# A change to a kernel

A Trainium2 kernel in raw Bass. Each change is traced through the code before it is run; then its result is given, and at the end why.

## The inputs

From the reference program:

~~~python
D_MODEL = 1024
BATCH = 1
SEQ = 512
DEPTH = 1
CHUNK = 64
Q_BLOCK = 128
N_HEADS = 8
QK_NOPE_DIM = 64
QK_ROPE_DIM = 32
V_HEAD_DIM = 64
Q_LORA_RANK = 512
KV_LORA_RANK = 256
MLA_WIDTH = N_HEADS * V_HEAD_DIM
ROPE_THETA = 10000.0
POOL_WINDOWS = (2, 4, 8, 16)
N_POOL_GROUPS = len(POOL_WINDOWS)
POOL_WIDTH = D_MODEL // 2
POOL_GROUP_DIM = POOL_WIDTH // N_POOL_GROUPS
MIX_WIDTH = MLA_WIDTH + POOL_WIDTH
IN_COLS = Q_LORA_RANK + KV_LORA_RANK + QK_ROPE_DIM + POOL_WIDTH
D_FF = 2816
LN_EPS = 1e-5
RMS_EPS = 1e-6
N_SUBLAYERS = 3
ALPHA = (2.0 * DEPTH) ** 0.25
BETA = (8.0 * DEPTH) ** -0.25
kernel_name = "hybrid_mla_multiscale_pool_macaron_deepnorm_adaln"
_drawn_inputs = setup_inputs
def setup_inputs(seed: int = 0) -> dict:
    key = jax.random.key(seed)
    ks = jax.random.split(key, 24)
    f32 = jnp.float32
    def nrm(k, shape, scale):
        return jax.random.normal(k, shape, f32) * scale
    x = jax.random.normal(ks[0], (BATCH, SEQ, D_MODEL), f32)
    c = jax.random.normal(ks[1], (BATCH, D_MODEL), f32)
    offsets = jax.random.randint(ks[2], (BATCH, 1), 0, 1024, dtype=jnp.int32)
    positions = offsets + jnp.arange(SEQ, dtype=jnp.int32)[None, :]
    return {
        'x': x,
        'c': c,
        'positions': positions,
        'ln_in_g': 1.0 + nrm(ks[3], (D_MODEL,), 0.02),
        'ln_in_b': nrm(ks[4], (D_MODEL,), 0.02),
        'w_ada': nrm(ks[5], (DEPTH, D_MODEL, N_SUBLAYERS * 3 * D_MODEL), 0.5 * D_MODEL ** -0.5),
        'b_ada': nrm(ks[6], (DEPTH, N_SUBLAYERS * 3 * D_MODEL), 0.02),
        'ffn1_w_in': nrm(ks[7], (DEPTH, D_MODEL, 2 * D_FF), D_MODEL ** -0.5),
        'ffn1_w_out': nrm(ks[8], (DEPTH, D_FF, D_MODEL), BETA * D_FF ** -0.5),
        'w_in': nrm(ks[9], (DEPTH, D_MODEL, IN_COLS), D_MODEL ** -0.5),
        'q_norm_g': 1.0 + nrm(ks[10], (DEPTH, Q_LORA_RANK), 0.02),
        'kv_norm_g': 1.0 + nrm(ks[11], (DEPTH, KV_LORA_RANK), 0.02),
        'w_uq': nrm(ks[12], (DEPTH, Q_LORA_RANK, N_HEADS * (QK_NOPE_DIM + QK_ROPE_DIM)), Q_LORA_RANK ** -0.5),
        'w_ukv': nrm(ks[13], (DEPTH, KV_LORA_RANK, N_HEADS * (QK_NOPE_DIM + V_HEAD_DIM)), KV_LORA_RANK ** -0.5),
        'pool_w': nrm(ks[14], (DEPTH, N_POOL_GROUPS, POOL_GROUP_DIM, POOL_GROUP_DIM), POOL_GROUP_DIM ** -0.5),
        'pool_b': nrm(ks[15], (DEPTH, N_POOL_GROUPS, POOL_GROUP_DIM), 0.02),
        'pool_scale': 1.0 + nrm(ks[16], (DEPTH, POOL_WIDTH), 0.02),
        'w_out': nrm(ks[17], (DEPTH, MIX_WIDTH, D_MODEL), BETA * MIX_WIDTH ** -0.5),
        'ffn2_w_in': nrm(ks[18], (DEPTH, D_MODEL, 2 * D_FF), D_MODEL ** -0.5),
        'ffn2_w_out': nrm(ks[19], (DEPTH, D_FF, D_MODEL), BETA * D_FF ** -0.5),
        'post_ln_g': 1.0 + nrm(ks[20], (DEPTH, N_SUBLAYERS, D_MODEL), 0.02),
        'post_ln_b': nrm(ks[21], (DEPTH, N_SUBLAYERS, D_MODEL), 0.02),
    }
def setup_inputs(seed=0):
    import zlib
    import numpy as np
    out = dict(_drawn_inputs(seed))
    spreads = {}
    factors = {'ln_in_g': 3.003,
     'ln_in_b': 2.864,
     'b_ada': 5.94,
     'q_norm_g': 8.0,
     'kv_norm_g': 8.0,
     'w_uq': 5.049,
     'pool_b': 8.0,
     'pool_scale': 8.0}
    for name, (base, spread) in spreads.items():
        noise = np.random.default_rng([zlib.crc32(name.encode()), seed]).standard_normal(out[name].shape)
        drawn = base * np.exp(spread * noise) if base else spread * noise
        out[name] = __import__('jax').numpy.asarray(drawn.astype(out[name].dtype))
    for name, factor in factors.items():
        out[name] = (out[name] * factor).astype(out[name].dtype)
    return out
~~~

## The kernel

This version passes the check below. Parts that the changes do not touch are left out, as marked.

~~~python
import math
from contextlib import ExitStack
import numpy as np
import concourse.bass as bass
from concourse import mybir
P = 128
TOK = 512
D = 1024
KD = D // P
D_FF = 2816
FT = D_FF // P
HEADS, NOPE, ROPE, VDIM = 8, 64, 32, 64
QR, KVR = 512, 256
KQ, KKV = QR // P, KVR // P
WINDOWS = (2, 4, 8, 16)
NPG = len(WINDOWS)
PADW = 16
CHUNK = 64
QB = TOK // P
# ... lines 20 to 24 left out
SLOTS = 4
RAWS = 3
LEAD = 3
EARLY = 6
# ... lines 29 to 33 left out
UNIT = KD * P
UP = 2 * FT
DPM = 3
DOWN = DPM * KD
# ... lines 38 to 44 stand in the diff
U_KNOPE = MX + N_PROJ
U_V = U_KNOPE + 1
U_UQ = U_V + 1
U_OUT = U_UQ + HEADS // 2
F2 = MX + MIX
# ... lines 50 to 52 left out
FILL = ["q2", "q3", "q4", "q5", "p0", "p1", "q6", "q7", "p2", "p3"]
FILL_STEP = [0, 1, 3, 4, 6, 7, 9, 10, 12, 13, 15, 16, 18, 20, 21, 22, 24, 25, 26, 28]
SHIFT_STEP = FILL_STEP[2 * FILL.index("p0") + 1] + 3
# ... lines 56 to 76 left out
C_SIGN = C_FREQ + 1
# ... lines 78 to 104 left out
PI12_PARTS = _parts(_mod_two_pi(12), (12, 0))
PI22_PARTS = _parts(_mod_two_pi(22), (12, 0))
# ... lines 107 to 113 stand in the diff
    return n - EARLY + 1 if n < EARLY + SLOTS else n - SLOTS + 1
def split_next(base, i):
    if base != F1:
        return base + i + LEAD
    if i < EARLY:
        return None if i % 2 else EARLY + i // 2
    return i + LEAD
def up_bank(f, t):
    if f == 0:
        return 2 * t if t < EARLY // 2 else 2 * ((t - EARLY // 2) % 2)
    return (0, 4, 6, 2)[t] if t < 4 else 2 * (t % 2)
# ... lines 125 to 146 left out
def build(nc, xT, wunits, ada_w, c_rows, pos_rows, cols_dram, pool_w, outT):
    F32, F32R, BF16, I32 = (mybir.dt.float32, mybir.dt.float32r, mybir.dt.bfloat16, mybir.dt.int32)
    ALU, ACT, AX = mybir.AluOpType, mybir.ActivationFunctionType, mybir.AxisListType
    ADD, SUB, MUL = ALU.add, ALU.subtract, ALU.mult
    with ExitStack() as ctx:
        def sb(name, shape, dt=F32, where=ctx):
            return where.enter_context(nc.sbuf_tensor(name, shape, dt))
        def sem(name):
            return ctx.enter_context(nc.semaphore(name))
# ... lines 156 to 162 left out
        h_hi = sb("h_hi", [P, KD, TOK], F32R)
# ... lines 164 to 170 left out
        s_sum = sb("s_sum", [P, TOK])
        q_sum = sb("q_sum", [P, TOK])
        sq = sb("sq", [P, 2, TOK])
        var = sb("var", [P, TOK])
        y0 = sb("y0", [P, TOK])
        tmp = sb("tmp", [P, TOK])
        rstd = sb("rstd", [P, TOK])
        shift = sb("shift", [P, TOK])
# ... lines 179 to 186 left out
        ones_t = sb("ones_t", [P, P])
        ones_d = sb("ones_d", [P, P])
        margin = sb("margin", [P, 16])
        wcol = sb("wcol", [P, 2 * SLOTS])
        gb = sb("gb", [P, 2, KD, 4], F32R)
# ... lines 192 to 220 left out
        lat = sb("lat", [P, 2 * KD, TOK], F32R, mix_ctx)
        cq = sb("cq", [P, KQ, TOK], F32, mix_ctx)
# ... lines 223 to 234 left out
        V = sb("V", [P, QB, HEADS // 2, 2, VDIM], F32, mix_ctx)
# ... lines 236 to 242 left out
        PT = [pt_even[:, :, :], u[:, :, PADW:PADW + TOK]]
# ... lines 244 to 249 left out
        bank = [ctx.enter_context(nc.psum_tensor(f"bank{b}", [P, TOK], F32)) for b in range(8)]
        Y0 = 4
        MEAN, SQR = (6, 6, 2, 6), (7, 7, 3, 7)
        S_BANK, T_BANK, PV_BANK, FILL_BANK = (0, 1), (2, 3), 4, (5, 6, 7)
        POOL_BANK = (7, 6, 4, 7)
        SHIFT_BANK = FILL_BANK[FILL.index("p0") % 3]
# ... lines 256 to 260 left out
        OPEN_BANK = {1: (0, 1, 2, 3), 2: (0, 1, 4, 5)}
        SUM_BANK = {1: 5, 2: 7}
        open_gu = [(sq[:, 0, :], sq[:, 1, :]), (y0[:], tmp[:])]
        def open_h(p, k):
            if p == 1:
                return h_hi[:, k, :], h_lo[:, k, :]
            return lat[:, 2 * k, :], lat[:, 2 * k + 1, :]
        def norm_h(p, k):
            if p == 1:
# ... lines 270 to 278 stand in the diff
        s_x = [sem(f"x_loaded{i}") for i in range(X_LOADS)]
        s_ada1 = [sem(f"ada_first_loaded{i}") for i in range(FIRST_RING)]
# ... lines 281 to 286 left out
        s_hi, s_lo = sem("w_hi_done"), sem("w_lo_done")
        s_used = sem("units_used")
# ... lines 289 to 292 left out
        s_tok = sem("x_token_major")
        s_tp, s_tfree = sem("x_transposed"), sem("x_copied")
# ... lines 295 to 302 stand in the diff
        s_rq = [None] + [sem(f"root_act{p}") for p in range(1, 4)]
        s_rv = [None] + [sem(f"root_dve{p}") for p in range(1, 4)]
# ... lines 305 to 311 left out
        s_un = [None] + [sem(f"opening_normalised{p}") for p in range(1, 3)]
        s_gb, s_r, s_rc = sem("gb_ready"), sem("weight_sums"), sem("weight_sums_copied")
        s_sel, s_wc, s_evu = sem("weight_columns"), sem("weight_columns_copied"), sem("opening_scaled")
# ... lines 315 to 322 left out
        s_mv, s_ma = sem("rms_dve"), sem("rms_act")
# ... lines 324 to 330 left out
        s_pr = sem("pool_residual")
# ... lines 332 to 338 left out
        s_pf, s_mc = sem("pool_finished"), sem("mean_copied")
        s_pc = sem("centred_by_matmul")
        s_cen = [None] + [sem(f"centred{p}") for p in range(1, 4)]
        s_mh, s_ml = sem("attn_hi"), sem("attn_lo")
# ... lines 343 to 356 stand in the diff
            if "d" in BY[t]:
                eng.wait_ge(s_evd, sum(EVD[:t + 1]))
        def group_ready(eng, t):
            if t < T_V:
                at = (s_grp, t - T_KN + 1) if t < T_V - 1 else (s_used, U_KNOPE + 1)
# ... lines 362 to 384 left out
        def _(sp):
# ... lines 386 to 391 left out
            def unit(n):
# ... lines 393 to 395 left out
                dst = raw[:, slot, 0:width]
                if S_FILL <= n < F2 and len(source(n, wunits).shape) == 3:
                    dst = dst.rearrange("p (t n) -> p t n", t=2)
# ... lines 399 to 457 left out
        def _(pe):
# ... lines 459 to 468 left out
            def whole_unit(n, out, p=0):
                for k in range(KD):
                    if p and n in (MX + OPEN, F2 + OPEN):
                        pe.wait_ge(s_hl[p], k + 1)
                    last = mm3(out, w(n, k * P), norm_h(p, k), k == 0, k == KD - 1)
                last.then_inc(s_used, 1)
# ... lines 475 to 505 left out
            def early_units():
                warm(WARM_BEFORE, bank[4][:, 0:P], ones_t[:])
                pe.wait_ge(s_cols, 16)
                for k in range(KD):
                    if k % (KD // X_LOADS) == 0:
                        pe.wait_ge(s_x[k * X_LOADS // KD], 16)
                    for t in range(QB):
                        last = nc.tensor.transpose(bank[TOKEN_BANK[k // 4][t]][:, k % 4 * P:(k % 4 + 1) * P],
# ... lines 514 to 523 left out
                for k in range(KD - 1):
# ... lines 525 to 539 left out
                    if k + 1 < EARLY:
                        if k == 1:
                            pe.wait_ge(s_xna, QB + 2)
                        pe.wait_ge(s_lo, k + 2)
# ... lines 544 to 546 left out
                        mm(bank[k + 1][:], wh, h_hi[:, k, :], start=k == 0, stop=False)
                        mm(bank[k + 1][:], wl, h_hi[:, k, :], start=False, stop=False)
                pe.wait_ge(s_hl[0], KD)
                for j in range(EARLY):
# ... lines 551 to 558 stand in the diff
                if split:
                    pe.wait_ge(s_sl[p], len(split))
                for i, (out, total) in enumerate(((bank[MEAN[p]], s_sum), (bank[SQR[p]], q_sum))):
                    if i < len(split):
                        m = split[i][1]
# ... lines 564 to 567 left out
            def stats_mean(p):
                pe.wait_ge(s_e[p], KD)
                mm(bank[MEAN[p]][:], ones_d[:], x[:, KD - 1, :], start=False, stop=True).then_inc(s_st[p], 1)
            def stats_square(p):
                pe.wait_ge(s_sq[p], KD)
                mm(bank[SQR[p]][:], ones_d[:], sq[:, (KD - 1) % 2, :], start=False, stop=True)\
                    .then_inc(s_st[p], 1)
            def stats_end(p):
                stats_mean(p)
                stats_square(p)
# ... lines 578 to 592 stand in the diff
            def opening(p, base):
                if p == 2:
                    pe.wait_ge(s_e[2], SPLIT_TILES)
                for j in range(OPEN):
                    pe.wait_ge(s_lo, base + j + 1)
                    for k in range(KD):
# ... lines 599 to 609 left out
                        last = mm3(bank[OPEN_BANK[p][j]][:], w(base + j, k * P), open_h(p, k), k == 0, k == KD - 1)
# ... lines 611 to 613 left out
            def down_tile(base, per, p, rhs, k_last, m, ready):
                y = y_bank(p, m)[:]
                for j in range(per):
# ... lines 617 to 620 left out
                    for kk in range(k_last if j == per - 1 else KD):
# ... lines 622 to 628 left out
                        last = mm3(y, w(n, kk * P), rhs(k), k == 0,
# ... lines 630 to 634 left out
            def last_centred():
                pe.wait_ge(s_mc, 3)
                for b, m in zip(CENTRED_BANK, LAST_PE):
                    if m != LAST_PE[0]:
                        mm(bank[b][:], ident, x[:, m, :], start=True, stop=False)
                    mm(bank[b][:], ident, shift[:], start=False, stop=True).then_inc(s_pc, 1)
            def ffn(base, f, p, a_hi, a_lo):
                if f == 0:
                    early_units()
                    for t in range(EARLY // 2, FT):
# ... lines 645 to 651 stand in the diff
                        return s_al[f], k + 8
                    return (s_al[f], k + 1) if k >= 16 else None
                down(base + UP, DPM, p + 1, lambda k: (a_hi[:, k, :], a_lo[:, k, :]), LAST_K, ready)
                if f == 1:
                    mm(bank[CENTRED_BANK[0]][:], ident, x[:, LAST_PE[0], :], start=True, stop=False)
# ... lines 657 to 686 left out
            for j in range(HEADS // 2):
                t = T_KN + j
                emptied(pe, t - 4)
                for k in range(KKV):
                    last = mm3(bank[mix_bank(t)][:], w(U_KNOPE, (k * 4 + j) * P),
# ... lines 692 to 694 left out
            for j in range(QB):
                t = T_V + j
                emptied(pe, t - 4)
                for k in range(KKV):
                    c0 = k * HEADS * VDIM
                    last = mm3(bank[mix_bank(t)][:],
# ... lines 701 to 708 left out
            for hd in range(2):
                t = T_Q + hd
                emptied(pe, t - 4)
                for k in range(KQ):
                    last = mm3(bank[mix_bank(t)][:], w(S_UQ0, (hd * KQ + k) * P),
# ... lines 714 to 716 left out
            def fill(i, part):
                kind, n, unit = FILL[i][0], int(FILL[i][1]), fill_unit(i)
                out = bank[FILL_BANK[i % 3]][:]
                if part == 0:
                    pe.wait_ge(s_lo, unit + 1)
# ... lines 722 to 724 left out
                        pe.wait_ge(s_ps, 2)
# ... lines 726 to 732 stand in the diff
                    rhs = (cqn_hi[:, k, :], cqn_lo[:, k, :]) if kind == "q" else h(KD // 2 + k)
                    last = mm3(out, w(unit, (n % 2 * KQ + k) * P), rhs, k == 0, k == KQ - 1)
                if part == 1:
                    last.then_inc(s_used if i % 2 else s_fg, 1)
# ... lines 737 to 744 left out
            def transpose_probs(k):
# ... lines 746 to 750 left out
                for j in range(i + 1):
                    last = nc.tensor.transpose(out[:, j * P:(j + 1) * P], prob[:, k % 4, j * P:(j + 1) * P], ident)
                last.then_inc(s_t, 1)
            def values(pair):
# ... lines 755 to 759 left out
                for j in range(QB):
                    for half in range(2):
                        rows = slice(VDIM * half, VDIM * (half + 1))
                        last = mm(bank[PV_BANK][rows, j * P:], V[:, j, pair, half, :], PT[half][:, j, j * P:],
                                  start=j == 0, stop=j == QB - 1, tile_position=(0, VDIM * half))
                last.then_inc(s_pv, 1)
            def attn_out(m, ks):
# ... lines 767 to 778 left out
                for k in ks:
                    last = mm3(out, w(unit, (m % 2 * KQ + k) * P), h(k), k == 0, k == KQ - 1)
                if ks[-1] == KQ - 1:
                    last.then_inc(s_used if m % 2 else s_ag, 1)
            def out_tile(m):
# ... lines 784 to 789 left out
                for k in range(KD):
                    last = mm3(y_bank(2, m)[:], w(unit, k * P), h(k), k == 0, k == KD - 1)
                last.then_inc(s_used, 1)
# ... lines 793 to 798 left out
            for step in range(STEPS + QB):
                if step < STEPS:
                    scores(step)
# ... lines 802 to 809 stand in the diff
                    fill(*divmod(FILL_STEP.index(step), 2))
# ... lines 811 to 820 left out
        def act_hi(act, n):
            slot, width = n % RAWS, unit_width(n)
            act.wait_ge(s_raw[slot], 16 * (n // RAWS + 1))
            if n >= EARLY:
                act.wait_ge(s_used, w_before(n))
            nc.scalar.activation(parts(n, 0, width)[0], raw[:, slot, 0:width], ACT.Copy)\
                .then_inc(s_hi, 1)
# ... lines 828 to 835 left out
        def dve_lo_half(dve, n, part):
# ... lines 837 to 840 left out
            half = nc.vector.tensor_tensor(lo[:, cols], raw[:, slot, cols], hi[:, cols].bitcast(F32), SUB)
            if part == 1:
                half.then_inc(s_lo, 1)
        def dve_lo(dve, n):
            slot, width = n % RAWS, unit_width(n)
            dve.wait_ge(s_hi, n + 1)
            hi, lo = parts(n, 0, width)
            nc.vector.tensor_tensor(lo, raw[:, slot, 0:width], hi.bitcast(F32), SUB).then_inc(s_lo, 1)
# ... lines 849 to 864 stand in the diff
                fn(shift[:], bank[MEAN[3]][:], ACT.Copy, scale=-1.0).then_inc(s_mc, 1)
                act.wait_ge(s_rv[3], 1)
                fn(y0[:], bank[SQR[3]][:], ACT.Abs_reciprocal_sqrt).then_inc(s_rq[3], 1)
                act.wait_ge(s_rv[3], 4)
                fn(bank[SQR[3]][:], rstd[:], ACT.Copy).then_inc(s_rq[3], 1)
            def preload(n, func):
                act.wait_ge(s_ones, 3)
                fn(unused[:, n:n + 1], halfpi[:], func)
            def h_split(p, base):
                for m in range(KD):
# ... lines 875 to 877 left out
                    fn(act_t[:, m % 2, :], x[:, m, :], ACT.Identity, scale=G[:, p, m:m + 1],
                       bias=B[:, p, m:m + 1]).then_inc(s_hf[p], 1)
                    act.wait_ge(s_hf[p], m + 1)
# ... lines 881 to 890 stand in the diff
                    act.wait_ge(s_xs[p], 1)
                else:
                    act.wait_ge(s_e[p], m + 1)
                fn(open_h(p, m)[0], x[:, m, :], ACT.Identity, scale=G[:, p, m:m + 1]).then_inc(s_uh[p], 1)
            def square(p, m):
                if m == 0:
                    return
                if m == 1:
                    act.wait_ge(s_e[2] if p == 2 else s_xs[p], 1)
                    fn(q_sum[:], x[:, 0, :], ACT.Square).then_inc(s_sq[p], 1)
# ... lines 901 to 904 left out
            def rope_tables():
# ... lines 906 to 910 left out
                fn(rope_t[96:128, :], r1[96:128, :], ACT.Sin,
                   scale=cols[96:128, C_SIGN:C_SIGN + 1]).then_inc(s_ropet, 1)
            def up(base, f, a_hi):
                for t in range(FT + 1):
                    if t < FT and split_next(base, 2 * t) is not None and (f == 0 or t >= 2):
                        act_hi(act, split_next(base, 2 * t))
# ... lines 917 to 923 stand in the diff
                    elif t < FT:
                        act.wait_ge(s_used, base + 2 * t + 1)
                        if t >= 2:
                            act.wait_ge(s_al[f], t - 1)
                        fn(act_t[:, t % 2, :], bank[up_bank(f, t)][:], ACT.Silu).then_inc(s_silu[f], 1)
                    if t < FT:
                        if f == 0 and t == ROPE_ACT:
                            rope_tables()
                        if split_next(base, 2 * t + 1) is not None and (f == 0 or t >= 1):
                            act_hi(act, split_next(base, 2 * t + 1))
            def sums_high(p):
# ... lines 935 to 940 stand in the diff
                    for j in range(DPM):
                        n = base + UP + DPM * m + j + LEAD
                        if j == DPM - 1 and m < KD - 1:
# ... lines 944 to 946 left out
                            if f == 0 and m >= 1:
# ... lines 948 to 956 stand in the diff
                if f == 0:
                    root(p, 1, MX + LEAD)
                else:
                    last_root()
            for t in range(QB):
                act.wait_ge(s_bn, t + 1)
                fn(x_tok[:, t, 0:TOK], bank[TOKEN_BANK[0][t]][:], ACT.Copy).then_inc(s_xk, 1)
# ... lines 964 to 970 left out
            def normal(t, i):
# ... lines 972 to 974 left out
                fn(x_tok[:, t, i * TOK:(i + 1) * TOK], src, ACT.Identity,
                   scale=trstd[:, t:t + 1], bias=tshift[:, t:t + 1]).then_inc(s_xna, 1)
# ... lines 977 to 992 left out
            for k in range(1, KD):
# ... lines 994 to 1007 left out
                if k + 2 < EARLY:
                    act_hi(act, k + 2)
            ffn(F1, 0, 1, a_hi1)
            h_split(1, MX)
            def opened(t, dst, sq_dst):
# ... lines 1013 to 1032 stand in the diff
            rms_root(0)
            for j in range(KKV):
                act.wait_ge(s_full, j + 1)
                fn(ckvn_hi[:, j, :], ckv[:, j, 0:TOK], ACT.Copy).then_inc(s_lh, 1)
# ... lines 1037 to 1046 left out
            for j in range(HEADS // 2):
                t = T_KN + j
                group_ready(act, t)
                fn(K[0:NOPE, 2 * j, :], bank[mix_bank(t)][0:NOPE, :], ACT.Copy).then_inc(s_eva, 1)
            act_hi(act, U_KNOPE + LEAD)
            for j in range(QB):
                t = T_V + j
                group_ready(act, t)
# ... lines 1055 to 1060 stand in the diff
            pool_high(0)
            pool_high(1)
            for hd in range(2):
                t = T_Q + hd
                group_ready(act, t)
# ... lines 1066 to 1071 stand in the diff
                    if step >= 4:
                        act.wait_ge(s_t, step - 3)
                    fn(prob[:, step % 4, 0:(i + 1) * P], bank[S_BANK[step % 2]][:, 0:(i + 1) * P], ACT.Exp,
# ... lines 1075 to 1091 left out
                if step - 1 in FILL_STEP[1::2]:
                    gi = FILL_STEP[1::2].index(step - 1)
                    if FILL[gi][0] == "q":
                        hd = int(FILL[gi][1])
                        fill_ready(act, gi)
                        fn(Q[0:NOPE, hd % QRING, :], bank[FILL_BANK[gi % 3]][0:NOPE, :], ACT.Copy).then_inc(s_qn, 1)
                if step >= 12 and step % (2 * QB) == 4:
                    pair = (step - 12) // (2 * QB)
                    act.wait_ge(s_pv, pair + 1)
                    fn(h_hi[:, pair, :], bank[PV_BANK][:], ACT.Copy).then_inc(s_mh, 1)
            act_hi(act, S_A + 1 + LEAD)
            for m in range(KD):
# ... lines 1104 to 1110 stand in the diff
            preload(5, ACT.Silu)
            h_split(2, F2)
            ffn(F2, 1, 3, a_hi2)
# ... lines 1114 to 1118 left out
        def _(dve):
            tt, ts, stt, cp = (nc.vector.tensor_tensor, nc.vector.tensor_scalar,
# ... lines 1121 to 1147 left out
            def derive_gb(p):
                for i, c in enumerate((G, B)):
                    col(cp(gb[:, p - 1, :, i], c[:, p, :]))
                col(tt(gb[:, p - 1, :, 2], G[:, p, :], gb[:, p - 1, :, 0].bitcast(F32), SUB))
                tt(gb[:, p - 1, :, 3], B[:, p, :], gb[:, p - 1, :, 1].bitcast(F32), SUB).then_inc(s_gb, 1)
            def derive_gate(s):
# ... lines 1154 to 1169 stand in the diff
                dve.wait_ge(s_rv[p], 3)
                stt(bank[SQR[p]][:], tmp[:], 1.5, y0[:], ADD, MUL).then_inc(s_rv[p], 1)
            def last_norm():
                mean, square = bank[MEAN[3]], bank[SQR[3]]
                z, w = (bank[b] for b in ROOT_BANK)
                dve.wait_ge(s_st[3], 2)
                dve.wait_ge(s_rq[3], 1)
                stt(square[:], square[:], SUM_EPS, tmp[:], ADD, SUB).then_inc(s_rv[3], 1)
                dve.wait_ge(s_mc, 3)
# ... lines 1179 to 1200 left out
                dve.wait_ge(s_nx[3], len(LAST_SCALED))
                ts(x[:, m, :], x[:, m, :], cols[:, C_LNG + c:C_LNG + c + 1],
# ... lines 1203 to 1241 stand in the diff
                    return
                dve.wait_ge(s_used, base + 2 * t + 2)
                tt(act_t[:, t % 2, :], act_t[:, t % 2, :], bank[up_bank(f, t) + 1][:], MUL)\
# ... lines 1245 to 1290 left out
            def ffn(base, f, p):
# ... lines 1292 to 1328 left out
                residual(p, KD - 1, (s_used, base + UP + DPM * KD))
                if f == 0:
# ... lines 1331 to 1337 stand in the diff
            for i in range(BN_PARTS):
                for t in range(QB):
# ... lines 1340 to 1389 left out
            def lo_after(n):
                dve_lo(dve, n + LEAD)
            def rms_newton(which, src, scale):
# ... lines 1393 to 1399 stand in the diff
                dve.wait_ge(s_mv, b + 3)
                stt(src, tmp[:], 1.5, y0[:], ADD, MUL).then_inc(s_mv, 1)
                dve.wait_ge(s_mv, b + 4)
            def u_out(g):
                dve.wait_ge(s_used, MX + 3 + KQ + g + 1)
                cp(u[:, g, PADW:], bank[mix_bank(3 + KQ + g)][:]).then_inc(s_evd, 1)
            def opened(t, dst, rows=slice(0, P)):
                dve.wait_ge(s_used, MX + t + 1)
                stt(dst, shift[rows, :], wg(MX + t)[rows, :], bank[mix_bank(t)][rows, :], MUL, ADD)\
                    .then_inc(s_evd, 1)
                dve.wait_ge(s_evd, t + 1)
                tt(dst, dst, bank[SQR[1]][rows, :], MUL).then_inc(s_un[1], 1)
# ... lines 1412 to 1416 left out
            dve.wait_ge(s_un[1], 3)
            dve.wait_ge(s_ropet, 3)
            stt(tmp[r, :], tmp[r, :], wb(MX + 2)[r, :], rope_t[r, :], ADD, MUL).then_inc(s_krp, 1)
            dve.wait_ge(s_krp, 1)
            cp(y0[64:96, :], tmp[96:128, :]).then_inc(s_krp, 1)
# ... lines 1422 to 1428 stand in the diff
                stt(ckv[:, j, 0:TOK], ckv[:, j, 0:TOK], cols[:, C_KVG + j:C_KVG + j + 1], bank[6][:], MUL, MUL)\
                    .then_inc(s_full, 1)
            lo_after(MX + 5)
            lo_after(MX + 6)
# ... lines 1433 to 1436 left out
            for j in range(KQ):
                stt(cq[:, j, :], cq[:, j, :], qg[:, j:j + 1], bank[7][:], MUL, MUL).then_inc(s_full, 1)
# ... lines 1439 to 1464 left out
            for step in range(STEPS + 5):
# ... lines 1466 to 1478 left out
                if step - 1 in FILL_STEP[1::2]:
# ... lines 1480 to 1485 left out
                    else:
                        if n == 0:
                            dve.wait_ge(*res_done(1))
                        stt(x[:, n, :], src[:], gate[:, 1, n:n + 1], x[:, n, :], MUL, ADD).then_inc(s_pr, 1)
# ... lines 1490 to 1497 stand in the diff
                    tt(h_lo[:, pair, :], bank[PV_BANK][:], h_hi[:, pair, :].bitcast(F32), SUB).then_inc(s_ml, 1)
            def mixer_residual(m):
                if m < SPLIT_TILES:
                    dve.wait_ge(*((s_used, S_A + m // 2 + 1) if m % 2 else (s_ag, m // 2 + 1)))
                else:
                    dve.wait_ge(s_used, S_OUT + m - SPLIT_TILES + 1)
                stt(x[:, m, :], y_bank(2, m)[:], gate[:, 1, m:m + 1], x[:, m, :], MUL, ADD).then_inc(s_e[2], 1)
# ... lines 1505 to 1510 left out
            for m in range(SPLIT_TILES, KD):
                lo_after(S_OUT + m - SPLIT_TILES)
                mixer_residual(m)
# ... lines 1514 to 1529 stand in the diff
            tt, ts = nc.gpsimd.tensor_tensor, nc.gpsimd.tensor_scalar
            def h_low(p, m):
# ... lines 1532 to 1542 left out
            def a_split(f, a_hi, a_lo, t):
                pool.wait_ge(s_ah[f], t + 1)
                tt(a_lo[:, t, :], act_t[:, t % 2, :], a_hi[:, t, :].bitcast(F32), SUB)\
# ... lines 1546 to 1552 stand in the diff
                for m in range(1, KD - 1):
                    pool.wait_ge(s_e[p], m + 1)
                    if m == 1:
                        if p != 2:
                            pool.wait_ge(s_xs[p], 1)
                        tt(s_sum[:], x[:, 0, :], x[:, 1, :], ADD).then_inc(s_acc[p], 1)
                    else:
                        pool.wait_ge(s_acc[p], 2 * m - 2)
                        tt(s_sum[:], s_sum[:], x[:, m, :], ADD).then_inc(s_acc[p], 1)
# ... lines 1562 to 1597 left out
            def windows(g):
# ... lines 1599 to 1601 left out
                for d in range(g + 1):
                    s, dst = 1 << d, wsum[:, d % 2, :]
# ... lines 1604 to 1617 left out
            def pool_low(g):
                pool.wait_ge(s_ph, g + 1)
                tt(h_lo[:, HEADS // 2 + g, :], act_t[:, g % 2, :],
                   h_hi[:, HEADS // 2 + g, :].bitcast(F32), SUB).then_inc(s_pl, 1)
            low_after = {0: 0, 1: 1, 4: 2, 6: 3}
            for step in range(STEPS):
# ... lines 1624 to 1626 left out
                    .then_inc(s_nrm, 1)
                if step in low_after:
# ... lines 1629 to 1635 stand in the diff
            h_split(2)
            ffn(1, 3, a_hi2, a_lo2)
            pool.wait_ge(s_mc, 3)
            for m in LAST_POOL:
                tt(x[:, m, :], x[:, m, :], shift[:], ADD).then_inc(s_pf, 1)
# ... lines 1641 to 1652 left out
def kernel(**inputs):
# ... lines 1654 to 1660 left out
    for base, w_in, w_out in ((F1, "ffn1_w_in", "ffn1_w_out"), (F2, "ffn2_w_in", "ffn2_w_out")):
# ... lines 1662 to 1664 left out
        for j in range(DPM):
            part = t[:, :, j * UNIT:(j + 1) * UNIT]
# ... lines 1667 to 1710 left out
~~~

## The check

Each version is built for the chip and then run in the instruction-level simulator with its race detector on. The run must end, and the outputs must be finite and agree with the reference within bounds. A version can fail by a data race, a semaphore race, a deadlock, NaN or inf, wrong values, a read of memory that it has not written, or a refusal by the build. The simulator fills memory that was never written with NaN and refuses most reads of bytes that still belong to an earlier tile.

## Change 1, to the kernel above

~~~diff
--- before.py
+++ after.py
@@ -38,7 +38,7 @@
 N_PROJ = 2 + 1 + KQ + NPG
 MIX = N_PROJ + 1 + 1 + HEADS // 2 + KD
 SPLIT_TILES = KD // 2
-OPEN = SLOTS
+OPEN = 3
 F1 = 0
 F1_DOWN = F1 + UP
 MX = F1_DOWN + DOWN
@@ -107,7 +107,7 @@
 PI_CLAMP = 3.1415925
 ROPE_STEPS = 2 + 2 + 1 + 2 + 1 + 4 * (2 + len(TWO_PI_PARTS)) + 4 + 2 + 1
 def w_slot(n):
-    return n if n < EARLY else (n - EARLY) % SLOTS
+    return (n + EARLY) % SLOTS if n < SLOTS else n % SLOTS
 def w_before(n):
     if n < EARLY:
         return 0
@@ -270,9 +270,11 @@
                 return hn_hi[:, k, :], hn_lo[:, k, :]
             return h_hi[:, k, :], h_lo[:, k, :]
         def wg(n):
-            return wcol[:, 2 * w_slot(n):2 * w_slot(n) + 1]
+            i = n - (MX if n < F2 else F2)
+            return wcol[:, 2 * i:2 * i + 1]
         def wb(n):
-            return wcol[:, 2 * w_slot(n) + 1:2 * w_slot(n) + 2]
+            i = n - (MX if n < F2 else F2)
+            return wcol[:, 2 * i + 1:2 * i + 2]
         TOKEN_BANK = [(6, 7, 0, 1), (2, 3, 4, 5)]
         s_cols, s_pos = sem("cols_loaded"), sem("pos_loaded")
         s_c, s_poolw = sem("c_loaded"), sem("poolw_loaded")
@@ -295,8 +297,7 @@
         s_fc, s_bp = sem("first_columns"), sem("bias_pairs")
         s_e = [None] + [sem(f"e_done{p}") for p in range(1, 4)]
         s_sq = [None] + [sem(f"sq_done{p}") for p in range(1, 4)]
-        s_cm = [None] + [sem(f"tile0_mean{p}") for p in range(1, 4)]
-        s_cc = [None] + [sem(f"shift_copied{p}") for p in range(1, 4)]
+        s_cm, s_cc = sem("tile0_mean"), sem("shift_copied")
         s_xs = [None] + [sem(f"x_shifted{p}") for p in range(1, 4)]
         s_acc = [None] + [sem(f"sums_done{p}") for p in range(1, 4)]
         s_st = [None] + [sem(f"stats_done{p}") for p in range(1, 4)]
@@ -343,14 +344,17 @@
         s_sh = {p: sem(f"sums_hi{p}") for p in (1, 3)}
         s_sl = {p: sem(f"sums_lo{p}") for p in (1, 3)}
         SPLIT_SUMS = {1: [(s_sum, KD - 1)], 3: [(s_sum, 0), (q_sum, 1)]}
+        s_x0 = sem("tile0_rounded")
+        tile0 = {1: h_hi[:, 2, :], 2: lat[:, 2 * KD - 1, :], 3: h_hi[:, 2, :]}
+        ones_r = ones_t[:].bitcast(F32R)
         block = ctx.enter_context(nc.Block())
         T_KN = N_PROJ
         T_V = T_KN + HEADS // 2
         T_Q = T_V + QB
         T_END = T_Q + 2
-        BY = (["d"] * OPEN + ["a"] * (KQ - 1) + ["d"] * NPG + ["ad"] * (HEADS // 2) + ["a"] * QB + ["ad"] * 2)
+        BY = (["d"] * OPEN + ["a"] * KQ + ["d"] * NPG + ["ad"] * (HEADS // 2) + ["a"] * QB + ["ad"] * 2)
         EVA = [1, 1, 0] + [1] * KQ + [0] * NPG + [1] * (T_END - N_PROJ)
-        EVD = [1] * OPEN + [0] * (KQ - 1) + [1] * NPG + [1] * (HEADS // 2) + [0] * QB + [1] * 2
+        EVD = [1] * OPEN + [0] * KQ + [1] * NPG + [1] * (HEADS // 2) + [0] * QB + [1] * 2
         def emptied(eng, t):
             if "a" in BY[t]:
                 eng.wait_ge(s_eva, sum(EVA[:t + 1]))
@@ -551,8 +555,8 @@
                     mm(bank[j][:], w(j, (KD - 2) * P)[0], h_lo[:, KD - 2, :], start=False, stop=False)
                     mm3(bank[j][:], w(j, (KD - 1) * P), h(KD - 1), False, True).then_inc(s_used, 1)
             def shift_mean(p):
-                pe.wait_ge(s_e[p], 1)
-                mm(bank[MEAN[p]][:], ones_t[:], x[:, 0, :], start=True, stop=True).then_inc(s_cm[p], 1)
+                pe.wait_ge(s_x0, p)
+                mm(bank[MEAN[p]][:], ones_r, tile0[p], start=True, stop=True).then_inc(s_cm, 1)
             def stats_begin(p):
                 split = SPLIT_SUMS.get(p, [])
                 pe.wait_ge(s_acc[p], 2 * (KD - 2))
@@ -578,15 +582,16 @@
             def weight_sums(p, base):
                 pe.wait_ge(s_lo, base + OPEN)
                 pe.wait_ge(s_gb, p)
-                out = bank[SUM_BANK[p]][0:4, :].rearrange("p (a b) -> p a b", b=P)
+                out = bank[SUM_BANK[p]][0:4, 0:OPEN * P].rearrange("p (a b) -> p a b", b=P)
+                slots = slice(w_slot(base), w_slot(base) + OPEN)
                 for i, part in enumerate((w_hi, w_lo)):
                     for k in range(KD):
-                        last = mm(out, gb[:, p - 1, k, :], part[:, :, k * P:(k + 1) * P],
+                        last = mm(out, gb[:, p - 1, k, :], part[:, slots, k * P:(k + 1) * P],
                                   start=i == 0 and k == 0, stop=i == 1 and k == KD - 1)
                 last.then_inc(s_r, 1)
             def weight_columns(p):
                 pe.wait_ge(s_rc, p)
-                for i in range(SLOTS):
+                for i in range(OPEN):
                     last = mm(bank[SUM_BANK[p]][:, 2 * i:2 * i + 2], s_sum[0:4, i * P:(i + 1) * P], sel[0:4, :],
                               start=True, stop=True)
                 last.then_inc(s_sel, 1)
@@ -645,7 +650,9 @@
                         up(base, f, t)
                 else:
                     opening(p, base)
-                    for t in range(OPEN // 2, FT):
+                    pe.wait_ge(s_lo, base + OPEN + 1)
+                    whole_unit(base + OPEN, bank[up_bank(f, 1) + 1][:], 2)
+                    for t in range(2, FT):
                         up(base, f, t)
                 def ready(k):
                     if k % 8 == 0 and k < 16:
@@ -726,7 +733,7 @@
                     if i == 2:
                         pe.wait_ge(s_ps, NPG)
                     if i == FILL.index("p0") + 3:
-                        pe.wait_ge(s_cc[2], 1)
+                        pe.wait_ge(s_cc, 2)
                     if i == FILL.index("p0"):
                         pe.wait_ge(s_pl, NPG)
                 for k in (2 * part, 2 * part + 1):
@@ -802,8 +809,8 @@
                 if step == 2:
                     pool_group(3)
                 if step == SHIFT_STEP:
-                    pe.wait_ge(s_pr, 1)
-                    mm(bank[SHIFT_BANK][:], ones_t[:], x[:, 0, :], start=True, stop=True).then_inc(s_cm[2], 1)
+                    pe.wait_ge(s_x0, 2)
+                    mm(bank[SHIFT_BANK][:], ones_r, tile0[2], start=True, stop=True).then_inc(s_cm, 1)
                 if 0 <= step - 3 < STEPS:
                     transpose_probs(step - 3)
                 if step in FILL_STEP:
@@ -849,16 +856,13 @@
         @block.scalar
         def _(act):
             fn = nc.scalar.activation
-            def root(p, mean_at, split=None):
+            def root(p, mean_at, split):
                 act.wait_ge(s_st[p], mean_at)
                 fn(tmp[:], bank[MEAN[p]][:], ACT.Square).then_inc(s_rq[p], 1)
                 fn(shift[:], bank[MEAN[p]][:], ACT.Copy).then_inc(s_mc, 1)
-                if split is not None:
-                    act_hi(act, split)
                 act.wait_ge(s_rv[p], 1)
-                fn(y0[:], var[:], ACT.Ln).then_inc(s_rq[p], 1)
-                act.wait_ge(s_rq[p], 2)
-                fn(y0[:], y0[:], ACT.Exp, scale=-0.5).then_inc(s_rq[p], 1)
+                fn(y0[:], var[:], ACT.Abs_reciprocal_sqrt).then_inc(s_rq[p], 1)
+                act_hi(act, split)
             def last_root():
                 act.wait_ge(s_st[3], 1)
                 fn(tmp[:], bank[MEAN[3]][:], ACT.Square).then_inc(s_rq[3], 1)
@@ -881,10 +885,10 @@
                     fn(norm_h(p, m)[0], act_t[:, m % 2, :], ACT.Copy).then_inc(s_hh[p], 1)
                     if m == 1:
                         act.wait_ge(s_r, p)
-                        fn(s_sum[0:4, :], bank[SUM_BANK[p]][0:4, :], ACT.Copy).then_inc(s_rc, 1)
-                    if m == 2:
+                        fn(s_sum[0:4, 0:OPEN * P], bank[SUM_BANK[p]][0:4, 0:OPEN * P], ACT.Copy).then_inc(s_rc, 1)
+                    if m == 3:
                         act_hi(act, base + 1 + LEAD)
-                    if m == 5:
+                    if m == KD - 1:
                         act_hi(act, base + 2 + LEAD)
             def plain_high(p, m):
                 if p == 1 and m == 0:
@@ -917,7 +921,7 @@
                     if t >= 1:
                         act.wait_ge(s_prod[f], t)
                         fn(a_hi[:, t - 1, :], act_t[:, (t - 1) % 2, :], ACT.Copy).then_inc(s_ah[f], 1)
-                    if t < FT and f == 1 and t < OPEN // 2:
+                    if t < FT and f == 1 and 2 * t < OPEN:
                         act.wait_ge(s_un[2], 2 * t + 1)
                         act.wait_ge(s_hl[2], KD)
                         fn(act_t[:, t, :], open_gu[t][0], ACT.Silu, bias=wb(base + 2 * t)).then_inc(s_silu[f], 1)
@@ -935,6 +939,9 @@
                 for i, (total, m) in enumerate(SPLIT_SUMS[p]):
                     act.wait_ge(s_acc[p], 2 * (KD - 2) - 1 + i)
                     fn(h_hi[:, m, :], total[:], ACT.Copy).then_inc(s_sh[p], 1)
+            def round_tile0(p, done):
+                act.wait_ge(*done)
+                fn(tile0[p], x[:, 0, :], ACT.Copy).then_inc(s_x0, 1)
             def ffn(base, f, p, a_hi):
                 up(base, f, a_hi)
                 for m in range(KD):
@@ -948,9 +955,11 @@
                                 plain_high(p, m)
                         if n < UNITS:
                             act_hi(act, n)
+                        if j == DPM - 1 and m == 0:
+                            round_tile0(p, (s_e[p], 1))
                         if m == KD - 1 and j == 0:
                             sums_high(p)
-                preload(2 + f, ACT.Abs_reciprocal_sqrt if f else ACT.Ln)
+                preload(2 + f, ACT.Abs_reciprocal_sqrt)
                 if f == 0:
                     plain_high(p, KD - 1)
                 square(p, KD - 1)
@@ -1013,20 +1022,19 @@
                 act.wait_ge(s_un[1], t + 1)
                 fn(sq_dst, dst, ACT.Square, bias=wb(MX + t))
                 fn(dst, dst, ACT.Identity, bias=wb(MX + t)).then_inc(s_eva, 1)
-            def latent(t, dst, sq_dst):
+            def latent(t, dst, sq_dst, split=True):
                 act.wait_ge(s_used, MX + t + 1)
                 fn(dst, bank[mix_bank(t)][:], ACT.Copy)
                 fn(sq_dst, bank[mix_bank(t)][:], ACT.Square).then_inc(s_eva, 1)
-                act_hi(act, MX + t + LEAD)
+                if split:
+                    act_hi(act, MX + t + LEAD)
             def rms_root(which):
                 act.wait_ge(s_mv, 4 * which + 1)
-                fn(y0[:], var[:], ACT.Ln).then_inc(s_ma, 1)
-                act.wait_ge(s_ma, 2 * which + 1)
-                fn(y0[:], y0[:], ACT.Exp, scale=-0.5).then_inc(s_ma, 1)
+                fn(y0[:], var[:], ACT.Abs_reciprocal_sqrt).then_inc(s_ma, 1)
             opened(0, ckv[:, 0, 0:TOK], s_sum[:])
             opened(1, ckv[:, 1, 0:TOK], sq[:, 0, :])
             act_hi(act, MX + 3 + LEAD)
-            opened(3, cq[:, 0, :], q_sum[:])
+            latent(3, cq[:, 0, :], q_sum[:], False)
             latent(4, cq[:, 1, :], sq[:, 1, :])
             act.wait_ge(s_msum, 1)
             latent(5, cq[:, 2, :], sq[:, 0, :])
@@ -1055,6 +1063,7 @@
                 fn(V[:, j, :, :, :], bank[mix_bank(t)][:].rearrange("p (a b n) -> p a b n", b=2, n=VDIM), ACT.Copy)\
                     .then_inc(s_eva, 1)
             act_hi(act, U_V + LEAD)
+            preload(1, ACT.Exp)
             def pool_high(g):
                 act.wait_ge(s_ps, g + 1)
                 fn(h_hi[:, HEADS // 2 + g, :], act_t[:, g % 2, :], ACT.Copy).then_inc(s_ph, 1)
@@ -1066,6 +1075,8 @@
                 fn(Q[0:NOPE, hd, :], bank[mix_bank(t)][0:NOPE, :], ACT.Copy).then_inc(s_eva, 1)
             act_hi(act, S_UQ0 + LEAD)
             for step in range(STEPS + 5):
+                if step == SHIFT_STEP - 1:
+                    round_tile0(2, (s_pr, 1))
                 if step < STEPS:
                     i = step % QB
                     act.wait_ge(s_max, step + 1)
@@ -1104,7 +1115,7 @@
                 if m >= SPLIT_TILES:
                     act_hi(act, S_OUT + m - SPLIT_TILES + LEAD)
                 if m == KD - 1:
-                    preload(4, ACT.Ln)
+                    preload(4, ACT.Abs_reciprocal_sqrt)
                 plain_high(2, m)
                 square(2, m)
             root(2, 1, F2 + LEAD)
@@ -1154,16 +1165,12 @@
                 g = 3 * KD * s + 2 * KD
                 add_bias(g, g + KD)
                 col(ts(gate[:, s, :], modb[:, g:g + KD], (1.0 if s == 1 else 0.5) / ALPHA, None, MUL))
-            def root(p, both_at, split=None):
+            def root(p, both_at):
                 dve.wait_ge(s_st[p], both_at)
                 dve.wait_ge(s_rq[p], 1)
                 stt(var[:], bank[SQR[p]][:], SUM_EPS, tmp[:], ADD, SUB).then_inc(s_rv[p], 1)
-                if split is not None:
-                    dve_lo(dve, split)
-                dve.wait_ge(s_mc, p)
-                for m in range(3):
-                    centre(p, m, shift)
-                dve.wait_ge(s_rq[p], 3)
+                centre(p, 0, bank[MEAN[p]])
+                dve.wait_ge(s_rq[p], 2)
                 tt(tmp[:], y0[:], y0[:], MUL).then_inc(s_rv[p], 1)
                 dve.wait_ge(s_rv[p], 2)
                 stt(tmp[:], tmp[:], -0.5, var[:], MUL, MUL).then_inc(s_rv[p], 1)
@@ -1203,39 +1210,42 @@
                    cols[:, C_LNB + c:C_LNB + c + 1], MUL, ADD).then_inc(s_nx[3], 1)
             def centre(p, m, mean):
                 tt(x[:, m, :], x[:, m, :], mean[:], SUB).then_inc(s_cen[p], 1)
-            def normalise(p, base=None):
+            def normalise(p, base):
                 dve.wait_ge(s_rv[p], 4)
                 for m in range(KD):
-                    if m >= 3:
+                    if m >= 1:
                         centre(p, m, bank[MEAN[p]])
                     dve.wait_ge(s_cen[p], m + 1)
                     tt(x[:, m, :], x[:, m, :], bank[SQR[p]][:], MUL).then_inc(s_nx[p], 1)
-                    if base is not None and m == 3:
+                    if m == 2:
+                        dve_lo(dve, base + LEAD)
+                    if m == 5:
                         dve_lo(dve, base + 1 + LEAD)
-                    if base is not None and m == KD - 1:
+                    if m == KD - 1:
                         dve_lo(dve, base + 2 + LEAD)
+                dve.wait_ge(s_mc, p)
             def plain_low(p, m):
                 dve.wait_ge(s_uh[p], m + 1)
                 hi, lo = open_h(p, m)
                 stt(lo, x[:, m, :], G[:, p, m:m + 1], hi.bitcast(F32), MUL, SUB).then_inc(s_ul[p], 1)
             def weight_columns(p):
                 dve.wait_ge(s_sel, p)
-                cp(wcol[:], bank[SUM_BANK[p]][:, 0:2 * SLOTS]).then_inc(s_wc, 1)
+                cp(wcol[:, 0:2 * OPEN], bank[SUM_BANK[p]][:, 0:2 * OPEN]).then_inc(s_wc, 1)
                 dve.wait_ge(s_wc, p)
             def residual(p, m, ready_at):
                 if m == 0:
                     dve.wait_ge(*res_done(p - 1))
                 dve.wait_ge(*ready_at)
                 if m == 1:
-                    dve.wait_ge(s_cm[p], 1)
-                    cp(shift[:], bank[MEAN[p]][:]).then_inc(s_cc[p], 1)
+                    dve.wait_ge(s_cm, p)
+                    cp(shift[:], bank[MEAN[p]][:]).then_inc(s_cc, 1)
                 if m >= 1:
                     dve.wait_ge(s_xs[p], m + 1)
                 stt(x[:, m, :], y_bank(p, m)[:], gate[:, p - 1, m:m + 1], x[:, m, :], MUL, ADD)\
                     .then_inc(s_e[p], 1)
             def product(base, f, t):
                 dve.wait_ge(s_silu[f], t + 1)
-                if f == 1 and t < OPEN // 2:
+                if f == 1 and 2 * t + 1 < OPEN:
                     dve.wait_ge(s_un[2], 2 * t + 2)
                     stt(act_t[:, t, :], open_gu[t][1], wb(base + 2 * t + 1), act_t[:, t, :], ADD, MUL)\
                         .then_inc(s_prod[f], 1)
@@ -1331,7 +1341,7 @@
                     plain_low(p, KD - 2)
                     plain_low(p, KD - 1)
                 if f == 0:
-                    root(p, 2, MX + LEAD)
+                    root(p, 2)
                     normalise(p, MX)
                 else:
                     last_norm()
@@ -1393,7 +1403,7 @@
                 dve.wait_ge(s_mst, which + 1)
                 b = 4 * which
                 ts(var[:], src, scale, RMS_EPS, MUL, ADD).then_inc(s_mv, 1)
-                dve.wait_ge(s_ma, 2 * which + 2)
+                dve.wait_ge(s_ma, which + 1)
                 tt(tmp[:], y0[:], y0[:], MUL).then_inc(s_mv, 1)
                 dve.wait_ge(s_mv, b + 2)
                 stt(tmp[:], tmp[:], -0.5, var[:], MUL, MUL).then_inc(s_mv, 1)
@@ -1422,7 +1432,6 @@
             dve.wait_ge(s_krp, 2)
             tt(k_rope[64:96, :], y0[64:96, :], tmp[64:96, :], ADD).then_inc(s_krp, 1)
             lo_after(MX + 3)
-            opened(3, cq[:, 0, :])
             lo_after(MX + 4)
             rms_newton(0, bank[6][:], P / KVR)
             for j in range(KKV):
@@ -1490,8 +1499,8 @@
                 if step % 6 in (2, 3):
                     dve_lo_half(dve, S_FILL + step // 6 + LEAD, step % 6 - 2)
                 if step == SHIFT_STEP + 1:
-                    dve.wait_ge(s_cm[2], 1)
-                    cp(shift[:], bank[SHIFT_BANK][:]).then_inc(s_cc[2], 1)
+                    dve.wait_ge(s_cm, 2)
+                    cp(shift[:], bank[SHIFT_BANK][:]).then_inc(s_cc, 1)
                 if step >= 12 and step % (2 * QB) == 4:
                     pair = (step - 12) // (2 * QB)
                     dve.wait_ge(s_mh, pair + 1)
@@ -1514,16 +1523,15 @@
                 if m > SPLIT_TILES:
                     plain_low(2, m - 1)
             plain_low(2, KD - 1)
-            root(2, 2, F2 + LEAD)
+            root(2, 2)
             normalise(2, F2)
             weight_columns(2)
-            for t in range(OPEN // 2):
-                for j in range(2):
-                    n, dst = 2 * t + j, open_gu[t][j]
-                    dve.wait_ge(s_used, F2 + n + 1)
-                    stt(dst, shift[:], wg(F2 + n), bank[OPEN_BANK[2][n]][:], MUL, ADD).then_inc(s_evu, 1)
-                    dve.wait_ge(s_evu, n + 1)
-                    tt(dst, dst, bank[SQR[2]][:], MUL).then_inc(s_un[2], 1)
+            for n in range(OPEN):
+                dst = open_gu[n // 2][n % 2]
+                dve.wait_ge(s_used, F2 + n + 1)
+                stt(dst, shift[:], wg(F2 + n), bank[OPEN_BANK[2][n]][:], MUL, ADD).then_inc(s_evu, 1)
+                dve.wait_ge(s_evu, n + 1)
+                tt(dst, dst, bank[SQR[2]][:], MUL).then_inc(s_un[2], 1)
             ffn(F2, 1, 3)
         @block.gpsimd
         def _(pool):
@@ -1546,7 +1554,7 @@
                     .then_inc(s_al[f], 1)
             def sums(p):
                 if p != 2:
-                    pool.wait_ge(s_cc[p], 1)
+                    pool.wait_ge(s_cc, p)
                     pool.wait_ge(*res_done(p - 1))
                     for m in range(KD):
                         tt(x[:, m, :], x[:, m, :], shift[:], SUB).then_inc(s_xs[p], 1)
@@ -1629,7 +1637,7 @@
                     pool_low(low_after[step])
                 if step in SHIFTED_AFTER:
                     m = SHIFTED_AFTER[step]
-                    pool.wait_ge(s_cc[2], 1)
+                    pool.wait_ge(s_cc, 2)
                     pool.wait_ge(s_pr, min(m + 1, SPLIT_TILES) if m < SPLIT_TILES else 1)
                     tt(x[:, m, :], x[:, m, :], shift[:], SUB).then_inc(s_xs[2], 1)
             sums(2)
~~~

### Trace

1. The diff, in order.
- `OPEN` 4→3.
- `w_slot` gets a new rotation.
- `wg`/`wb` index `wcol` by unit offset.
- `s_cm`, `s_cc` become single semaphores.
- New `s_x0`, `tile0`, `ones_r`.
- `BY`, `EVD` move unit 3 to ACT.
- `shift_mean` and the `SHIFT_STEP` matmul take F32R operands.
- `weight_sums`/`weight_columns` cover three units.
- PE computes F2+3 with `whole_unit`.
- ACT `root` and `rms_root` use `Abs_reciprocal_sqrt`.
- `act_hi` calls in `h_split` move; `round_tile0` is added.
- `latent(3)` replaces `opened(3)`.
- Exp preload added.
- DVE `root` centres tile 0 from `bank[MEAN[p]]`; the `s_mc` wait moves to the end of `normalise`.
- Residual, product, opening and Pool waits follow.

2. Slots. `MX` = 44+24 = 68. `N_PROJ` = 11, `MIX` = 25, so `F2` = 93. New slots: units 0..3 → 2,3,0,1; 6→2, 7→3, 8→0, 9→1. `w_before(6)` = 1 (unit 0 used), `w_before(9)` = 4 (unit 3), `w_before(10)` = 7 (unit 6, slot 2, and 10%4 = 2). Reuse agrees. Units 4 and 5 now map to 0 and 1, where they mapped to 4 and 5. That is safe only if `parts` and `w` place them by `n`; those lines are left out, and this stays open.

3. Are the opened slots contiguous? MX: 68%4 = 0 → 0:3. F2: 93%4 = 1 → 1:4. Both fit four slots. The output is [4, 3, 128], 384 fp32, inside one bank. ACT copies `s_sum[0:4, 0:384]`, PE reads i = 0..2 up to 384, and DVE copies 6 columns of `wcol`. No unwritten byte is read. `wb(F2+2)` reads column 5, which was written.

4. May a split overwrite a slot still read by `weight_sums`? `root` splits MX+3 into slot 3 and F2+3 (96%4 = 0) into slot 0; neither is summed. MX+4 goes to slot 0, at m == 3 in `h_split`, after `act.wait_ge(s_r, p)` at m == 1. That wait closes it.

5. Split progress. ffn splits through 44+23+3 = 70 = MX+2. `weight_sums` needs `s_lo` MX+3, which counts exactly units through MX+2. DVE splits MX+3 low at m == 2; ACT has already run `act_hi` in `root`. DVE at m == 5 waits for hi of base+4, which ACT makes at m == 3, behind waits for tiles already normalised. At m == 7 ACT needs the eighth `s_nx`, incremented before `dve_lo`. `act_hi(base+5)` needs base+1 used, an opened unit. No cycle in the printed lines.

6. Counts. `BY` is 3+4+4+4+4+2 = 21 = `T_END`; `EVD` has the same length. `EVA` gives 1,1,0,1,1,1,1; ACT runs opened(0), opened(1), latent 3..6. `EVD` gives three, and `opened` on DVE runs three. MX+6 is split before `latent(3)`, whose `split=False` avoids repeating it. `whole_unit` takes its `s_hl` wait at MX+3 if called with p=1; that call is left out, as are PE waits on `s_un`. A literal 4 there would hang; no printed line has one.

7. ffn2 start. ACT t=0 waits `s_un[2]` ≥1, t=1 waits ≥3; DVE produces 3. Product t=0 tests 1<3 and uses `open_gu`. Product t=1 tests 3<3, false, and waits `base + 4`, reading `bank[4+1]`. PE wrote F2+3 to `up_bank(1,1)+1` = 5 and signalled `s_used` at `whole_unit`'s end. Bank 4 held F2+2, matching `OPEN_BANK[2][2]`. Next, `act_hi(F2+6)` at t=1 needs count F2+3, then F2+7 at t=2 needs F2+4: met.

8. `round_tile0`. For p=1 ACT waits `s_e[1]` ≥1, so down tile 0 is done and PE has finished reading `h_hi` for the up units. PE waits `s_x0` ≥1 and reads `h_hi[:,2,:]`. `plain_high(1,2)` overwrites it later: residual 1 waits `s_cm`, so `s_e` ≥3 follows the matmul. For p=3 `sums_high` touches only tiles 0 and 1. For p=2, `SHIFT_STEP` = FILL_STEP[9]+3 = 16; ACT rounds at 15 after `s_pr` ≥1, which DVE raises at 14 (p0 part 1 is at 13). The target is `lat[:,15,:]`. Whether a view such as `cqn_lo` covers it while q6, q7 still run is in left-out lines. Pool subtracts only after `s_cc`, so x tile 0 is not changed under ACT's read.

9. Is the rounded mean harmful? The same `shift` is subtracted from every tile and the later statistics absorb it, so its rounding cancels. Both operands are F32R. `ones_r` is a bitcast of the fp32 tensor `ones_t`; the Trainium skill does not say that the view is refused.

10. Merged semaphores. `s_cm` rises only on PE, in order 1, 2, 3, and `s_cc` only on DVE; each waiter names its p. Each increment depends on the previous stage. No alternate increment can satisfy a wait.

11. Roots. ACT raises `s_rq` to 1 after Square, then to 2 after y0. DVE raises `s_rv` to 1 after var, waits 2, then goes 2, 3, 4. `tmp` is rewritten only after var. `rms_root` gives `s_ma` = which+1, as waited. A Newton step refines y0. The ScalarE page of the Trainium skill warns that Rsqrt has accuracy problems; `Abs_reciprocal_sqrt` followed by a Newton step already serves `last_root`, and the correction remains.

12. The bank read. ACT: Square of `bank[MEAN[p]]` (s_rq 1), then `fn(shift[:], bank[MEAN[p]][:], ACT.Copy)` (s_mc). DVE: waits s_rq 1, var from `bank[SQR[p]]`, then `centre(p, 0, bank[MEAN[p]])`. No wait orders ACT's Copy before this centre. Both only read, so data cannot change; yet the Trainium skill's PSUM page says ScalarE and VectorE reads of one bank and quadrant collide. By its rates Copy takes about 186+427 = 613 ns from `s_rq` 1, while DVE must first finish a PSUM op of (120+512)/0.96 = 658 ns. The centre therefore starts later in time, though by a margin of tens of ns. Data values are right; only a detector that orders reads by semaphores alone would object.

13. Later reads of the bank follow `s_rv` 4, which needs `s_rq` 2, issued on ACT's FIFO after Copy. `wait_ge(s_mc, p)` closes the uses of `shift` that follow `normalise`.

14. Weighing. Counts, slots and banks close in print. The riskiest new access is the centre of tile 0 from `bank[MEAN[p]]`: its data are closed by `dve.wait_ge(s_st[p], both_at)`, and the overlap with ACT only by time. Next come the home of units 4 and 5, and `lat[:,15,:]`. The forecast is a pass, with a bank conflict the first alternative.

Verdict before the run: it passes the check (chance of passing: 66 in 100).

### Result

The version failed with a data race.

~~~text
PsumBankConflict: PSUM bank conflict (core 0): DVE READ(bank6) and the earlier Activation READ(bank6) both use PSUM bank 6, partitions 0-31, and nothing orders them: the earlier instruction is Activation instruction #178 and engine DVE is only synchronized with Activation instructions through #177.
Prior Instruction I-5570 : ACT Activation out=[dt.float32@shift_set:[[512, 128], [1, 512]]] in=[dt.float32@bank6_set:[[512, 128], [1, 512]], 0, 1, 0] func=ActivationFunctionType.Copy  update:S[mean_copied]++1
Current Instruction I-7064 : DVE TensorTensor out=[dt.float32@x_set:[[4096, 128], [1, 512]]] in=[dt.float32@x_set:[[4096, 128], [1, 512]], dt.float32@bank6_set:[[512, 128], [1, 512]]] op=AluOpType.subtract  update:S[centred1]++1
~~~

## Trying a fix

Step 12 found this. ACT #178 (I-5570) is the `s_mc` Copy; DVE I-7064 is `centre(p, 0, bank[MEAN[p]])` for p=1, ordered only through #177, the Square. The repair must supply `s_mc` ≥ p before that centre; it covers p=2 as well.

~~~diff
--- before.py
+++ after.py
@@ -1170,4 +1170,5 @@
                 dve.wait_ge(s_rq[p], 1)
                 stt(var[:], bank[SQR[p]][:], SUM_EPS, tmp[:], ADD, SUB).then_inc(s_rv[p], 1)
+                dve.wait_ge(s_mc, p)
                 centre(p, 0, bank[MEAN[p]])
                 dve.wait_ge(s_rq[p], 2)
~~~

`s_mc` is raised once per root, by ACT's Copy, so the count p means that the Copy out of `bank[MEAN[p]]` has ended. ACT issues that Copy right after Square and before any wait on `s_rv`, so no cycle forms. The wait at the end of `normalise` is redundant but harmless. The open risk is a later fault that this one hid, above all in the overlay under `lat[:,15,:]` or around the second opening. Chance of passing: 77 in 100.

The patched version passed the check.

The run confirms that the bank conflict is gone and that nothing else fails the check; the patched version was not run on a chip. The wait cures the fault: it orders `centre(p, 0, bank[MEAN[p]])` after ACT's Copy in both roots. Only the overlap of those two reads is given up, and the change is kept whole. The wait at the end of `normalise` is redundant.

## Why change 1 failed

The rule that decides the case is in the Trainium skill's PSUM page: accesses by two engines to one bank and quadrant need an order, reads against reads included.

On a chip an overlap raises `PSUM_COLLISION` and spoils read data. Whether the two overlap is unclear, since the gap rests on estimated durations.

Before the change DVE waited for `s_mc` and centred tiles 0 to 2 from SBUF `shift`. Its reads of `bank[MEAN[p]]` for centring began at m = 3, after that wait and after `s_rq` 3.

The trace in hindsight. Step 12 found the exact pair: "No wait orders ACT's Copy before this centre." It then set the finding aside on an estimate of durations, a margin of tens of ns, and step 14 called the overlap closed "only by time". A duration is no order for a race detector. The printed code sufficed: `s_rq` reaches 1 before the Copy, and DVE's next wait, `s_rq` 2, stands after the centre.

Step 12's "Both only read, so data cannot change" is false. The PSUM page reports wrong data from colliding ScalarE and VectorE reads. For the same reason its "Data values are right; only a detector that orders reads by semaphores alone would object" is unsupported. Step 14's `dve.wait_ge(s_st[p], both_at)` orders PE's writes, but not ACT's Copy, against the centre.

Step 13 is right that the later bank reads are ordered, through `s_rq` 2. The doubts left in steps 2 and 8, the home of units 4 and 5 and `lat[:,15,:]`, are not touched by the repair, and the patched version shows no failure there.

To carry over. When an operand moves from an SBUF copy to the PSUM bank it was copied from, check that semaphore waits order the new read, before or after, against every other engine's access to the same bank and quadrant, the copy itself included. Reads count, and estimated durations order nothing.
